# A change to a kernel

A Trainium2 kernel in raw Bass. Each change is traced through the code before it is run; then its result is given, and at the end why.

## The inputs

From the reference program:

~~~python
D_MODEL = 1024
BATCH = 1
SEQ = 512
DEPTH = 2
N_MIXERS = 2
HEAD_DIM = 64
A_Q_HEADS = 12
A_KV_HEADS = 4
A_GROUP = A_Q_HEADS // A_KV_HEADS
WINDOW = 128
BLOCK = 128
SPAN = BLOCK + 2 * WINDOW
B_HEADS = 12
GRID_W = 64
NB_ROWS_MAX = 8
NB_COLS = 16
MEM_HEADS = 4
MEM_LEN = 256
N_BUCKETS = 32
MAX_DISTANCE = 128
D_FF = -(-8 * D_MODEL // (3 * 256)) * 256
RMS_EPS = 1e-6
A_IN = (A_Q_HEADS + 2 * A_KV_HEADS + MEM_HEADS) * HEAD_DIM
B_IN = (3 * B_HEADS + MEM_HEADS) * HEAD_DIM
MIX_WIDTH = (A_Q_HEADS + MEM_HEADS) * HEAD_DIM
NEG = -1e30
DEPTH_2 = 1
DIL_GROUPS = ((128, 1), (512, 4), (2048, 16))
DIL_HEADS_PER_GROUP = 4
N_DIL_HEADS = DIL_HEADS_PER_GROUP * len(DIL_GROUPS)
N_SB_HEADS = 8
DIL_WIDTH = N_DIL_HEADS * HEAD_DIM
DIL_OUT_WIDTH = DIL_HEADS_PER_GROUP * HEAD_DIM
SB_WIDTH = N_SB_HEADS * HEAD_DIM
D_FF_2 = 4 * D_MODEL
NEG_INF = -1e30
IN_COLS = 3 * DIL_WIDTH + 3 * SB_WIDTH + 2 * D_MODEL
_drawn_inputs = setup_inputs
def setup_inputs(seed=0):
    out = dict(first_inputs(seed))
    for name, value in second_inputs(seed + 1).items():
        if name != "x":
            out[name + "_2"] = value
    return out
def setup_inputs(seed=0):
    import zlib
    import numpy as np
    out = dict(_drawn_inputs(seed))
    spreads = {}
    factors = {'sink_a': 8.0,
     'norm_mix_g_2': 8.0,
     'b_gate_2': 8.0,
     'norm_mlp_g_2': 5.097,
     'norm_final_g_2': 2.895}
    for name, (base, spread) in spreads.items():
        noise = np.random.default_rng([zlib.crc32(name.encode()), seed]).standard_normal(out[name].shape)
        drawn = base * np.exp(spread * noise) if base else spread * noise
        out[name] = __import__('jax').numpy.asarray(drawn.astype(out[name].dtype))
    for name, factor in factors.items():
        out[name] = (out[name] * factor).astype(out[name].dtype)
    return out
~~~

## The kernel

This version passes the check below. Parts that the changes do not touch are left out, as marked.

~~~python
import math
from contextlib import ExitStack
import numpy as np
import concourse.bass as bass
from concourse import mybir
P = 128
D = 1024
S = 512
DC = D // P
HD = 64
MEM = 256
FF = 2816
# ... lines 13 to 15 left out
NEG = -1e30
BIG = 3e38
N_HEADS = 12
N_SB = 8
# ... lines 20 to 27 left out
def program(nc, t, out):
# ... lines 29 to 34 left out
    def tiles_of(w, n, first=0):
# ... lines 36 to 56 left out
    v_sb = value_units(t["w_v_sb"], 2)
    gates_sb = Stage([tiles_of(t["w_gates"], 1, 2 * q + 1)[0] for q in range(DC)])
    gates = Stage([tile for q in range(DC) for tile in (
        tiles_of(t["w_gates"], 1, 2 * q) + [[(unit(t["w_up_dil"][q], 2), 0, 2)], [(unit(t["w_up_sb"][q], 4), 2, 4)]])])
# ... lines 61 to 66 left out
    with ExitStack() as ctx:
        at = [(nc.sbuf_base + 31) // 32 * 32]
        def place(name, shape, dt=F32, offset=None):
            size = 4 * int(np.prod(shape[1:]))
            if offset is None:
                offset = at[0]
                at[0] += (size + 31) // 32 * 32
            return nc.alloc_sbuf_tensor_at(name, shape, dt, offset=offset)
# ... lines 75 to 85 left out
        K = 1024
        a_hi = place("a_hi", [P, FC, S], F32R)
        a_lo = place("a_lo", [P, FC, S], F32R)
        low, high = big, big + 44 * K
# ... lines 90 to 92 left out
        v_buf = place("v_buf", [P, 4, 768], F32, high)
        prob = place("prob", [P, 3, 1280], F32, high + 12 * K)
        pt1 = place("pt1", [P, 1280], F32, high + 27 * K)
        pt_dil = place("pt_dil", [P, 4, S], F32, high + 24 * K)
        bias_dil1 = place("bias_dil1", [P, 1536], F32, low + 36 * K)
        prob_short = place("prob_short", [P, 6, S], F32, high + 12 * K)
        pt_short = place("pt_short", [P, 4, S], F32, low + 28 * K)
        bias_grid = place("bias_grid", [P, 4, 640], F32, high + 24 * K)
        grid_masks = place("grid_masks", [P, 640], F32, high + 34 * K)
# ... lines 102 to 108 stand in the diff
        hc_lo = place("hc_lo", [P, DC, S], F32R, high + 28 * K)
        mh_hi = a_hi[:, 18:22, :].rearrange("p a (b t) -> p (a b) t", b=2)
        mh_lo = a_lo[:, 18:22, :].rearrange("p a (b t) -> p (a b) t", b=2)
        o2_hi, o2_lo = a_hi[:, 16:22, :], a_lo[:, 16:22, :]
        f_in_big = place("f_in_big", [P, DC, S], F32, low)
        y_buf = place("y_buf", [P, DC, S], F32, low)
        sq_x = place("sq_x", [P, DC, S], F32, low + 8 * K)
        sq_mem = place("sq_mem", [P, DC, MEM], F32, low + 28 * K)
        bias_at = at[0]
# ... lines 118 to 124 stand in the diff
        pts_dil = [pt_dil[:, i, :] for i in range(4)]
        bias_dil = [bias_dil0, bias_dil1]
        pts_short = [pt_short[:, i, :] for i in range(4)]
# ... lines 128 to 130 left out
        col = place("col", [P, 8])
        col_mem = place("col_mem", [P, 2])
        sb_qk = place("sb_qk", [P, 4, S], F32, at[0])
        mk = place("mk", [P, 2, 2, MEM])
        mv = place("mv", [P, 2, 2, 256])
        ident = place("ident", [P, P])
# ... lines 137 to 143 stand in the diff
        eps = place("eps", [P, 1])
        low_stat = place("low_stat", [P, 4, 2, 4])
        sums = place("sums", [P, 4, 2, 4])
        den = place("den", [P, 4, 2])
        rden = place("rden", [P, 4, 2])
        one_hot = place("one_hot", [32, S], F32, high + 12 * K)
        table = place("table", [32, N_HEADS], F32, high + 14 * K)
        window = place("window", [N_HEADS, S], F32, high + 15 * K)
        toeplitz = place("toeplitz", [N_HEADS, S], F32, high + 17 * K)
        assert at[0] <= nc.sbuf_usable_end, at[0]
        ps = [ctx.enter_context(nc.psum_tensor(f"bank{i}", [P, 512], F32)) for i in range(8)]
        def sem(name):
            return ctx.enter_context(nc.semaphore(name))
        w_loaded = [sem(f"w_loaded{i}") for i in range(4)]
        w_hi_done, w_split, unit_done = sem("w_hi_done"), sem("w_split"), sem("unit_done")
        acc_read_act, merged = sem("acc_read_act"), sem("merged")
        consts_in, mem_in, table_in, gains_in = sem("consts_in"), sem("mem_in"), sem("table_in"), sem("gains_in")
        x_in = [sem(f"x_in{i}") for i in range(4)]
        consts_set, ones_set = sem("consts_set"), sem("ones_set")
        sq_done, sq_pooled, sq_summed = sem("sq_done"), sem("sq_pooled"), sem("sq_summed")
        ln_done, rstd_done, col_ready, col_read = sem("ln_done"), sem("rstd_done"), sem("col_ready"), sem("col_read")
        h_hi_done, h_ready = sem("h_hi_done"), sem("h_ready")
        hi_classed, lo_classed = sem("hi_classed"), sem("lo_classed")
        x_ready, t_done = sem("x_ready"), sem("t_done")
        acc_read_dve = sem("acc_read_dve")
        act_done, prod_done, a_hi_done, a_ready = sem("act_done"), sem("prod_done"), sem("a_hi_done"), sem("a_ready")
        table_mm, table_set, table_out = sem("table_mm"), sem("table_set"), sem("table_out")
        bias_in = [sem(f"bias_in{i}") for i in range(4)]
        bias_set, masks_in, x_turned = sem("bias_set"), sem("masks_in"), sem("x_turned")
        s_ready, s_masked, p_exp = sem("s_ready"), sem("s_masked"), sem("p_exp")
        den_done, rden_done, p_ready = sem("den_done"), sem("rden_done"), sem("p_ready")
        t_ready, pt_copied, pv_done = sem("t_ready"), sem("pt_copied"), sem("pv_done")
        o_hi_done, o_ready = sem("o_hi_done"), sem("o_ready")
# ... lines 177 to 182 stand in the diff
        def reordered(layer, dst, src):
            if layer == 0:
                return dst.rearrange("p (q r) -> p r q", q=GRID), src.rearrange("p (r q) -> p r q", q=GRID)
            return dst.rearrange("p (r q) -> p q r", q=GRID), src.rearrange("p (q r) -> p q r", q=GRID)
# ... lines 187 to 190 left out
        def classed(dst, src):
# ... lines 192 to 198 left out
        sb_q = [sb_qk[:, i, :] for i in range(4)]
        sb_k = [sq[:, 0, :], sq[:, 1, :], sq_sum[:, :], sb_key[:, :]]
# ... lines 201 to 224 left out
        def rows(half):
            return slice(64 * half, 64 * half + 64)
# ... lines 227 to 272 left out
        def dilated_steps():
            steps = []
            for p in range(2):
                for i in range(4):
# ... lines 277 to 281 left out
                    for half in range(2):
# ... lines 283 to 296 left out
                        both.append(dict(scores=scores, bias=bias_dil[half][:, b0:b0 + width], width=width,
                                         keys=width, first_key=0, sink=None, at=0))
# ... lines 299 to 308 left out
        STICK = {0: (0, 0, 0), 1: (1, 0, 512), 3: (1, 384, 896), 2: (2, 0, 1024)}
# ... lines 310 to 312 left out
        def _(sp):
            def load(u):
                src, chunks = units[u]
                if u >= 4:
                    sp.wait_ge(unit_done, u - 3)
                sp.dma_start(slot(w_raw, u), src.rearrange("p c j -> p (c j)")).then_inc(w_loaded[u % 4], 16)
            def load_x(part):
                cs = slice(2 * part, 2 * part + 2)
                sp.dma_start(xT[:, cs, :], t["xT"][:, cs, :]).then_inc(x_in[part], 16)
# ... lines 322 to 329 left out
            sp.dma_start(memT[:, :, :], t["memT"]).then_inc(mem_in, 16)
            sp.dma_start(one_hot[:, :], t["one_hot"]).then_inc(table_in, 16)
            sp.dma_start(table[:, :], t["t5_table"]).then_inc(table_in, 16)
# ... lines 333 to 339 stand in the diff
            for c in range(DC):
                sp.wait_ge(y_ready, c + 1)
                sp.dma_start(out[:, c, :], y_buf[:, c, :]).then_inc(y_out, 16)
            sp.wait_ge(y_out, 16 * DC)
        @block.gpsimd
        def _(pool):
            nc.gpsimd.memset(ones[:, :], 1.0).then_inc(ones_set, 1)
            nc.gpsimd.memset(raw[:, 1, :P], -1.0).then_inc(consts_set, 1)
# ... lines 348 to 359 left out
            def sum_kept(n, kept, width):
                pool.wait_ge(sq_summed, n)
                for c in range(1, DC):
                    pool.wait_ge(sq_done, DC * n + c + 1)
                    first = kept[:, 0, :] if c == 1 else sq_sum[:, :width]
                    if c > 1:
                        pool.wait_ge(sq_pooled, stat_count(n) + c - 1)
                    nc.gpsimd.tensor_tensor(sq_sum[:, :width], first, kept[:, c, :], ALU.add).then_inc(sq_pooled, 1)
            pool.wait_ge(h_ready, DC - 1)
            sum_kept(0, sq_x, S)
            pool.wait_ge(table_set, 1)
            pool.dma_start(t["table_scratch"], toeplitz[:, :].rearrange("h (o s) -> h o s", o=1)
# ... lines 372 to 378 stand in the diff
                before = masked[0]
                through = []
                for st in attention[phase]:
                    masked[0] += 2 * len(st.pieces)
                    if st.biased and st.last:
                        through.append(masked[0])
                ring = 1 if phase == 2 else 2
                for pair in range(len(through)):
                    if pair >= ring or before:
                        pool.wait_ge(s_masked, through[pair - ring] if pair >= ring else before)
# ... lines 389 to 402 left out
                    if phase == 1:
                        for half in range(2):
# ... lines 405 to 407 left out
                            for dst, src in ((slice(256, 448), slice(64, 256)), (slice(448, 640), slice(0, 192)),
                                             (slice(0, 256), slice(0, 256))):
                                if dst.start == 0:
                                    pool.wait_ge(bias_set, 24 + 3 * (2 * pair + half) + 2)
                                nc.gpsimd.tensor_tensor(bias_grid[:, slot, dst], table_of[:, src],
                                                        grid_masks[:, dst], ALU.add).then_inc(bias_set, 1)
            for layer in range(2):
# ... lines 415 to 420 left out
                sum_kept(3 + 4 * layer, sq_x, S)
                sum_streamed(4 + 4 * layer)
# ... lines 423 to 436 stand in the diff
        def _(act):
            act.dma_start(gains[:, :], t["gains"]).then_inc(gains_in, 16)
            ahead, side = [0], [0]
            n_x, n_prod, n_dve = [0], [0], [0]
            def hi_to(u):
                while ahead[0] <= min(u, N_UNITS - 1):
                    v = ahead[0]
                    act.wait_ge(w_loaded[v % 4], 16 * (v // 4 + 1))
                    nc.scalar.copy(slot(w_hi, v), slot(w_raw, v)).then_inc(w_hi_done, 1)
                    ahead[0] += 1
            def dense(st, read=lambda k, acc, done: None, early=0):
                for k in range(len(st.tiles)):
                    for u, _, _ in st.tiles[k]:
                        hi_to(u + 3)
                    if k == len(st.tiles) - 1:
                        hi_to(st.after(k) + 1 + early)
                    read(k, bank_of(st, side[0], k), st.after(k))
                side[0] += 1
            def values(groups, read):
                for g, us in enumerate(groups):
                    for u in us:
                        hi_to(u + 3)
                    act.wait_ge(unit_done, us[-1] + 1)
                    read(g, [ps[4 * (side[0] % 2) + kt] for kt in range(4)])
                    side[0] += 1
# ... lines 462 to 469 left out
            def statistic(n, dst, acc, width=S):
# ... lines 471 to 475 left out
                nc.scalar.activation(dst[:, :width], acc[:, :width], ACT.Ln, bias=eps[:, 0:1],
                                     scale=1.0 / D).then_inc(ln_done, 1)
# ... lines 478 to 534 left out
            def copy_output(phase, d, steps, o_hi):
# ... lines 536 to 538 left out
                dst, src = o_hi[:, steps[d].pair, :], bank_in(phase, 6 + steps[d].pair_no % 2)[:, :]
                if phase == 2:
                    dst, src = unclassed(dst, src)
# ... lines 542 to 563 left out
            masked, turned, pv = [0], [0], [0]
            logs_and_exps()
            act.wait_ge(gains_in, 16)
            for c in range(DC):
# ... lines 568 to 570 left out
                if c < 3:
                    hi_to(c)
                if c == 3:
                    for early in range(3):
                        nc.scalar.activation(sq_x[:, early, :], xT[:, early, :], ACT.Square).then_inc(sq_done, 1)
                if c >= 3:
                    nc.scalar.activation(sq_x[:, c, :], xT[:, c, :], ACT.Square).then_inc(sq_done, 1)
# ... lines 578 to 584 stand in the diff
                nc.scalar.activation(sq_mem[:, c, :], memT[:, c, :], ACT.Square).then_inc(sq_done, 1)
            def mem_values(layer):
                def read(g, accs):
                    for kt in range(2):
                        nc.scalar.activation(mv[:, layer, kt, :], accs[kt][:, :256], ACT.Copy,
                                             scale=col_mem[:, kt:kt + 1]).then_inc(acc_read_act, 1)
                return read
            def read_values(g, accs, at_=0):
                for kt in range(4):
                    nc.scalar.activation(v_buf[:, kt, 256 * g:256 * g + 256], accs[kt][:, :256], ACT.Copy,
                                         scale=col[:, at_ + kt:at_ + kt + 1]).then_inc(acc_read_act, 1)
# ... lines 596 to 603 left out
            def read_gate(k, acc, done):
                p, pair = k // 2 % 2, k // 2
# ... lines 606 to 658 left out
            turned_read = columns(6, col, 8)
            def read_classes(k, acc, done):
                if 2 <= k < 2 + DC:
                    act.wait_ge(h_hi_done, 6 * DC + k - 1)
                    nc.scalar.copy(class_major(hc_hi[:, k - 2, :]),
                                   by_class(h_hi[:, k - 2, :].bitcast(F32))).then_inc(hi_classed, 1)
                turned_read(k, acc, done)
            dense(proj_dil, read_classes)
            n_dve[0] += 18
# ... lines 668 to 675 stand in the diff
                        act.wait_ge(l_ready, s - 1)
                    for b, (c, w) in enumerate(STICK_BANKS):
                        act.wait_ge(z_ready, 3 * s + b + 1)
                        nc.scalar.activation(L[:, c:c + w], ps[3 * (s % 2) + b][:, :w], ACT.Abs).then_inc(z_abs, 1)
                    act.wait_ge(z_abs, 3 * (s + 1))
                    nc.scalar.activation(L, L, ACT.Exp, scale=-1.0).then_inc(e_done, 1)
                    act.wait_ge(e_done, s + 1)
# ... lines 683 to 702 stand in the diff
                                     bias=gains[:, G_BIAS + 8 * of + q:G_BIAS + 8 * of + q + 1]).then_inc(act_done, 1)
            def read_gates(k, acc, done):
                q, j = k // 3, k % 3
                if j == 0:
                    act.wait_ge(acc_read_dve, n_dve[0] + k + 1)
                    sigmoid(act_out[:, q % 2, :], 0, q)
                    sigmoid(gate_sb[:, q, :], 1, q)
                elif j == 2:
                    act.wait_ge(merged, q + 1)
                    nc.scalar.copy(a_hi[:, q, :], raw[:, 0, :]).then_inc(a_hi_done, 1)
# ... lines 713 to 741 left out
        def _(dve):
            ahead, side = [0], [0]
            n_h, n_prod, n_a, n_dve, n_silu, n_td, n_x = [0], [0], [0], [0], [0], [0], [0]
            def lo_to(u):
                while ahead[0] <= min(u, N_UNITS - 1):
                    v = ahead[0]
                    dve.wait_ge(w_hi_done, v + 1)
                    nc.vector.tensor_tensor(slot(w_lo, v), slot(w_raw, v), slot(w_hi, v).bitcast(F32),
                                            ALU.subtract).then_inc(w_split, 1)
                    ahead[0] += 1
            def dense(st, read=lambda k, acc, done: None, early=0):
                for k in range(len(st.tiles)):
                    for u, _, _ in st.tiles[k]:
                        lo_to(u + 3)
                    if k == len(st.tiles) - 1:
                        lo_to(st.after(k) + 1 + early)
                    read(k, bank_of(st, side[0], k), st.after(k))
                side[0] += 1
            def values(groups):
                for us in groups:
                    for u in us:
                        lo_to(u + 3)
                side[0] += len(groups)
# ... lines 765 to 806 left out
            def softmax(phase, o_hi, o_lo, beside=None, read=None):
                steps = attention[phase]
                n = len(steps)
                for s in range(n + S_LAG_V):
# ... lines 811 to 835 left out
                    if 0 <= d < n:
# ... lines 837 to 848 left out
                        for half in range(2):
                            part = prob_of(phase, d, half)[:, :steps[d].width]
                            nc.vector.tensor_scalar(part, part, rden[:, i, half:half + 1], None, ALU.mult).then_inc(p_ready, 1)
                    d = s - S_LAG_V
                    if 0 <= d < n and steps[d].last:
# ... lines 854 to 856 left out
                        dst, src = o_lo[:, st.pair, :], bank_in(phase, 6 + st.pair_no % 2)[:, :]
                        lead = o_hi[:, st.pair, :].bitcast(F32)
                        if phase == 2:
                            lead = unclassed(lead, src)[0]
                            dst, src = unclassed(dst, src)
                        nc.vector.tensor_tensor(dst, src, lead, ALU.subtract).then_inc(o_ready, 1)
# ... lines 863 to 868 left out
            def bias_load(phase, pair, half):
                return (2 * (pair % 2) + half, pair // 2 + 1) if phase == 0 else (half, 6 + pair + 1)
            for c in range(DC):
                trail(c, xT[:, c, :], h_hi[:, c, :], h_lo[:, c, :], G_MIX_PRE)
                if c < 3:
                    lo_to(c)
            n_h[0] += DC
# ... lines 876 to 884 stand in the diff
            n_h[0] += DC
            def read_proj_a(k, acc, done):
                if k == 0:
                    dve.wait_ge(rstd_done, 1)
                if 6 <= k < 8:
                    dve.wait_ge(unit_done, done)
                    for kv in range(2):
                        for half in range(2):
                            nc.vector.tensor_tensor(k_buf[rows(half), 2 * (k - 6) + kv, :], acc[rows(kv), :],
                                                    rstd[rows(kv), :], ALU.mult).then_inc(acc_read_dve, 1)
# ... lines 895 to 908 left out
            def read_gate_up(k, acc, done):
                p, pair = k // 2 % 2, k // 2
                dve.wait_ge(unit_done, done)
                dst, of = reordered(layer, (act_out, raw)[k % 2][:, p, :], acc[:, :])
# ... lines 913 to 953 left out
            def read_dilated(k, acc, done):
                dve.wait_ge(unit_done, done)
                dst, src, root = q_buf[:, k, :] if k < 6 else k2_buf[:, k - 6, :], acc[:, :], rstd[:, :]
                scale = HD ** -0.5 if k < 6 else 1.0
                def write(of, part, roots):
                    nc.vector.scalar_tensor_tensor(of, part, scale, roots, ALU.mult, ALU.mult).then_inc(acc_read_dve, 1)
                if k < 2:
                    for i in range(4):
                        tile = slice(P * i, P * i + P)
                        root_i = classed(dst[:, tile], root[:, tile])[1]
                        write(*classed(dst[:, tile], src[:, tile]), root_i)
                elif k in (6, 7):
                    write(dst, src, root)
                else:
                    write(*classed(dst, src), classed(dst, root)[1])
                if 2 <= k < 2 + DC:
                    dve.wait_ge(h_ready, 6 * DC + k - 1)
                    nc.vector.tensor_copy(class_major(hc_lo[:, k - 2, :]),
                                          by_class(h_lo[:, k - 2, :].bitcast(F32))).then_inc(lo_classed, 1)
# ... lines 973 to 1002 stand in the diff
                    nc.vector.tensor_tensor(gate_sb[:, s, :], ps[7][:, :], rstd[:, :], ALU.mult).then_inc(acc_read_dve, 1)
            n_dve[0] += DC
            def read_gates(k, acc, done):
                q, j = k // 3, k % 3
                dve.wait_ge(unit_done, done)
                if j == 0:
                    nc.vector.tensor_tensor(act_out[:, q % 2, :], acc[:, :], rstd[:, :], ALU.mult).then_inc(acc_read_dve, 1)
# ... lines 1010 to 1012 left out
                nc.vector.tensor_tensor(raw[:, j - 1, :], acc[:, :], gate, ALU.mult).then_inc(acc_read_dve, 1)
                if j == 2:
                    dve.wait_ge(acc_read_dve, n_dve[0] + k + 1)
                    nc.vector.tensor_tensor(raw[:, 0, :], raw[:, 0, :], raw[:, 1, :], ALU.add).then_inc(merged, 1)
                    dve.wait_ge(a_hi_done, n_a[0] + q + 1)
                    nc.vector.tensor_tensor(a_lo[:, q, :], raw[:, 0, :], a_hi[:, q, :].bitcast(F32),
                                            ALU.subtract).then_inc(a_ready, 1)
# ... lines 1020 to 1052 left out
        def _(pe):
# ... lines 1054 to 1087 left out
            def dense(st, rhs, reads, wait_rhs=lambda chunk: None, hooks={}):
                begin_side()
                seen = 0
                for k, i, c in chunk_order(st):
                    u, first, m = st.tiles[k][i]
                    if i == 0 and c == 0 and bank_before(st, k) >= 0:
                        s, n = reads(bank_before(st, k))
                        pe.wait_ge(s, n)
                    if c == 0:
                        pe.wait_ge(w_split, u + 1)
                    chunk = first + c
                    if k == 0:
                        wait_rhs(chunk)
                    hi, lo = rhs(chunk) if st is not gates or k % 3 == 0 else (o2_hi[:, chunk, :], o2_lo[:, chunk, :])
                    acc = bank_of(st, side[0], k)[:, :st.width]
                    cols = slice(P * c, P * c + P)
                    w1, w2 = w_hi[:, u % 4, cols], w_lo[:, u % 4, cols]
                    start, end = i == 0 and c == 0, i == len(st.tiles[k]) - 1 and c == m - 1
                    mm(acc, w1, hi, start=start, stop=False)
                    mm(acc, w1, lo, start=False, stop=False)
                    last = mm(acc, w2, hi, start=False, stop=end)
                    if c == m - 1:
                        last.then_inc(unit_done, 1)
                    if (k, chunk) in hooks:
                        hooks[k, chunk]()
            def tile_part(st, k, rhs, chunks, counted):
# ... lines 1114 to 1118 left out
                for c in chunks:
# ... lines 1120 to 1124 left out
                    last = mm(ps[7][:, :], w2, hi, start=False, stop=c == DC - 1)
                if chunks[-1] == DC - 1:
                    last.then_inc(unit_done, 1)
            def reads_of(sem_, base, counts=None):
                return lambda k: (sem_, base + (k + 1 if counts is None else sum(counts[:k + 1])))
            def value_tile(us, base, hi, lo, kt):
                keys = slice(P * kt, P * kt + P)
                for half, u in enumerate(us):
                    if kt == 0:
                        pe.wait_ge(w_split, u + 1)
                    for c in range(4):
                        cols = slice(256 * c, 256 * c + 256)
                        w1, w2 = w_hi[:, u % 4, cols], w_lo[:, u % 4, cols]
                        a1, a2 = hi[:, 4 * half + c, keys], lo[:, 4 * half + c, keys]
                        acc = ps[base + kt][:, :256]
                        mm(acc, a1, w1, start=half == 0 and c == 0, stop=False)
                        mm(acc, a1, w2, start=False, stop=False)
# ... lines 1142 to 1147 stand in the diff
                    for half, u in enumerate(us):
                        pe.wait_ge(w_split, u + 1)
                        for c in range(4):
                            cols = slice(256 * c, 256 * c + 256)
                            w1, w2 = w_hi[:, u % 4, cols], w_lo[:, u % 4, cols]
                            for kt in range(tiles):
                                keys = slice(P * kt, P * kt + P)
                                a1, a2 = hi[:, 4 * half + c, keys], lo[:, 4 * half + c, keys]
                                acc = ps[4 * (side[0] % 2) + kt][:, :256]
                                mm(acc, a1, w1, start=half == 0 and c == 0, stop=False)
                                mm(acc, a1, w2, start=False, stop=False)
                                last = mm(acc, a2, w1, start=False, stop=half == 1 and c == 3)
                        last.then_inc(unit_done, 1)
                    end_side(act=reads * tiles)
# ... lines 1162 to 1180 left out
            def turn_rms(n, src, tiles, acc, first=0, classes=False):
                def turn():
# ... lines 1183 to 1185 left out
                    for kt in range(tiles):
                        last = mm(acc[:, first + kt:first + kt + 1], src[:, P * kt:P * kt + P], ident[:, 0:1],
# ... lines 1188 to 1198 left out
            def softmax(phase, beside=None, rhs=None, after=None):
# ... lines 1200 to 1202 left out
                for s in range(n + S_LAG_V):
# ... lines 1204 to 1261 left out
                    if 0 <= d < n:
                        for half in range(2):
# ... lines 1264 to 1267 left out
                            at_ = steps[d].pieces[0][half]["first_key"]
                            for kt, (first, w) in enumerate(steps[d].blocks):
                                last = nc.tensor.transpose(bank_in(phase, 4 + turned[0] % 2)[:w, P * kt:P * kt + P],
# ... lines 1271 to 1275 left out
            scored, ready, turned, copied, heads = [0], [0], [0], [0], [0]
            def turn_table():
                pe.wait_ge(table_in, 48)
                mm(ps[4][:N_HEADS, :], table[:, :], one_hot[:, :], start=True, stop=True).then_inc(table_mm, 1)
# ... lines 1280 to 1289 left out
            for layer in range(2):
                n = 5 * layer
                old = 4 * ((side[0] + 1) % 2)
                if layer == 0:
                    n_h[0] += DC
# ... lines 1295 to 1301 stand in the diff
                    hooks = {(3, 0): turn_table, (5, 2): add_first, (8, 3): add_all(1, ps[old], MEM), (9, 3): turn_both}
                else:
                    hooks = {(5, 2): add_all(n, ps[old]), (6, 3): turn_rms(n, rstd, 4, ps[old])}
                dense(proj[layer], h, reads_of(acc_read_dve, n_dve[0], counts), wait_h, hooks)
                end_side(dve=sum(counts), lent=sum(counts[:7]))
                if layer == 0:
                    n_h[0] += DC
                    dense(mem_k[0], mh, None, wait_h)
# ... lines 1310 to 1312 left out
                if layer == 0:
                    n_h[0] += DC
                    dense(mem_k[1], mh, None, wait_h)
# ... lines 1316 to 1318 left out
                for inner in range(2):
                    n = 2 + 4 * layer + 2 * inner
                    new, old = 4 * (side[0] % 2), 4 * ((side[0] + 1) % 2)
                    last = (DC - 1, (4, 14)[inner])
# ... lines 1323 to 1343 left out
            dense(proj_dil, h, reads_of(acc_read_dve, n_dve[0], counts), wait_h,
# ... lines 1345 to 1352 left out
            for kt in range(4):
                if kt == 0:
                    pe.wait_ge(pt_copied, copied[0])
                if kt == 2:
                    pe.wait_ge(o_ready, heads[0])
                    pe.wait_ge(acc_read_dve, n_dve[0])
                value_tile(v_sb[1], 4, h_hi, h_lo, kt)
# ... lines 1360 to 1380 stand in the diff
                    z = [ps[3 * (e % 2) + b] for b in range(3)]
                    pe.wait_ge(l_ready, e + 1)
                    for b, kts in enumerate(((0,), (1, 3), (2,))):
# ... lines 1384 to 1419 stand in the diff
            new = 4 * (side[0] % 2)
            dense(w_out2, a, reads_of(x_ready, n_x[0]), wait_a(DC))
# ... lines 1422 to 1426 left out
            for hf in range(2):
                dense(mlp_in[hf], h, reads_of(acc_read_dve, n_dve[0]), wait_h if hf == 0 else (lambda c: None),
# ... lines 1429 to 1431 left out
                last = side[0]
                dense(mlp_out[hf], a, reads_of(x_ready, n_x[0]), wait_a(16),
# ... lines 1434 to 1446 left out
def _constants():
# ... lines 1448 to 1450 left out
    for q0, k0, keys in ((16, 8, 32), (0, 0, 24), (48, 40, 24)):
# ... lines 1452 to 1458 left out
    for head in range(4):
        at = 0
        for i in range(4):
            own = 32 * (i + 1)
# ... lines 1463 to 1465 left out
            for reach, seen, slope in ((back, (back >= 0) & (back <= 128), slopes[head]),
# ... lines 1467 to 1469 left out
                alibi[head, :, at:at + w] = np.where(seen, -(slope * reach.astype(np.float32)), np.float32(NEG))
                at += w
    k, m = np.arange(P)[:, None], np.arange(P)[None, :]
    return {
        "one_hot": _t5_one_hot(),
        "window": np.tile(window, (12, 1)),
# ... lines 1476 to 1482 stand in the diff
    k, n = w.shape
    return np.ascontiguousarray(w.reshape(k // P, P, n // P, P).transpose(2, 1, 0, 3))
# ... lines 1485 to 1548 left out
~~~

## The check

Each version is built for the chip and then run in the instruction-level simulator with its race detector on. The run must end, and the outputs must be finite and agree with the reference within bounds. A version can fail by a data race, a semaphore race, a deadlock, NaN or inf, wrong values, a read of memory that it has not written, or a refusal by the build. The simulator fills memory that was never written with NaN and refuses most reads of bytes that still belong to an earlier tile.

## Change 1, to the kernel above

~~~diff
--- before.py
+++ after.py
@@ -102,7 +102,6 @@
         gate_sb = place("gate_sb", [P, DC, S], F32, low)
         L_hi = place("L_hi", [P, 1280], F32R, low + 16 * K)
         L_lo = place("L_lo", [P, 1280], F32R, low + 21 * K)
-        ident_r = place("ident_r", [P, P], F32R, low + 26 * K)
         sb_key = place("sb_key", [P, S], F32, low + 29 * K)
         memT = place("memT", [P, DC, MEM], F32, high + 20 * K)
         hc_hi = place("hc_hi", [P, DC, S], F32R, high + 12 * K)
@@ -118,7 +117,10 @@
         bias_dil0 = place("bias_dil0", [P, 1536])
         at[0] += 4 * 2 * 1280 - 4 * 1536
         bias_window = place("bias_window", [P, 4, 386], F32, bias_at)
+        sb_ks = place("sb_ks", [P, 2, S], F32R, bias_at)
+        sb_qs = place("sb_qs", [P, 2, S], F32R, bias_at + 4 * K)
         sq = place("sq", [P, 2, S])
+        sb_ql = place("sb_ql", [P, 2, S], F32R, at[0])
         raw = place("raw", [P, 2, S])
         act_out = place("act_out", [P, 2, S])
         probs_short = [prob_short[:, i, :] for i in range(6)]
@@ -137,7 +139,6 @@
         ones = place("ones", [P, P])
         neg_tri = place("neg_tri", [P, P], F32R)
         neg_ones = place("neg_ones", [P, P], F32R)
-        unseen = place("unseen", [P, P], F32R)
         zero_bias = place("zero_bias", [P, MEM])
         gains = place("gains", [P, N_GAINS])
         sinks = place("sinks", [P, N_HEADS])
@@ -177,6 +178,7 @@
         z_ready, z_abs, e_done, l_done = sem("z_ready"), sem("z_abs"), sem("e_done"), sem("l_done")
         l_hi_done, l_ready, masks_rounded = sem("l_hi_done"), sem("l_ready"), sem("masks_rounded")
         l_set, l_masked, c_ready, a_exp = sem("l_set"), sem("l_masked"), sem("c_ready"), sem("a_exp")
+        a_masked, sb_hi, sb_lo, v_ready = sem("a_masked"), sem("sb_hi"), sem("sb_lo"), sem("v_ready")
         y_ready, y_out = sem("y_ready"), sem("y_out")
         def slot(tensor, u):
             return tensor[:, u % 4, :units[u][1] * P]
@@ -333,7 +335,6 @@
             sp.dma_start(window[:, :], t["window"]).then_inc(table_in, 16)
             sp.dma_start(ident[:, :], t["ident"]).then_inc(consts_in, 16)
             sp.dma_start(raw[:, 0, :P], t["neg_tri"]).then_inc(consts_in, 16)
-            sp.dma_start(raw[:, 0, P:2 * P], t["unseen"]).then_inc(consts_in, 16)
             sp.dma_start(sinks[:, :], t["sinks"]).then_inc(consts_in, 16)
             for u in range(4, N_UNITS):
                 load(u)
@@ -372,7 +373,7 @@
                            .to_broadcast([N_HEADS, 23, S])).then_inc(table_out, 16)
             sum_kept(1, sq_mem, MEM)
             pool.wait_ge(table_out, 16)
-            pool.wait_ge(consts_in, 64)
+            pool.wait_ge(consts_in, 48)
             masked = [0]
             loads = [0, 0, 0, 0]
             def biases(phase):
@@ -423,14 +424,20 @@
                 pool.wait_ge(h_ready, DC * (5, 7)[layer] - 1)
                 sum_kept(5 + 4 * layer, sq_x, S)
             biases(2)
-            for h in range(N_SB):
-                L = prob[:, h % 2, :]
-                pool.wait_ge(l_set, 3 * (h + 1))
+            def select_seen(of):
                 for kt in range(4):
                     c = STICK[kt][2]
-                    nc.gpsimd.affine_select(out=L[:, c:c + P], in_=L[:, c:c + P], compare_op=ALU.is_gt,
-                                            fill=0.0, base=0, pattern=[[1, P]],
-                                            channel_multiplier=-1).then_inc(l_masked, 1)
+                    last = nc.gpsimd.affine_select(out=of[:, c:c + P], in_=of[:, c:c + P], compare_op=ALU.is_gt,
+                                                   fill=0.0, base=0, pattern=[[1, P]], channel_multiplier=-1)
+                return last
+            for s in range(N_SB + 1):
+                if s < N_SB:
+                    pool.wait_ge(l_set, 3 * (s + 1))
+                    select_seen(prob[:, s % 2, :]).then_inc(l_masked, 1)
+                h = s - 1
+                if h >= 0:
+                    pool.wait_ge(a_exp, 3 * (h + 1))
+                    select_seen((prob[:, 2, :], pt1[:, :])[h % 2]).then_inc(a_masked, 1)
             sum_streamed(10)
             sum_streamed(11)
         @block.scalar
@@ -578,7 +585,7 @@
             hi_to(7)
             act.wait_ge(consts_set, 3)
             statistic(0, rstd, ps[4])
-            act.wait_ge(consts_in, 64)
+            act.wait_ge(consts_in, 48)
             act.wait_ge(mem_in, 16)
             for c in range(DC):
                 lead(c, memT[:, c, :], mh_hi[:, c, :], G_MEM)
@@ -668,8 +675,31 @@
             values(v_dil, read_dilated_values)
             softmax(2, o2_hi, proj_sb)
             n_dve[0] += 8
-            values(v_sb, read_values)
+            def read_value_tiles(g, us):
+                for kt in range(4):
+                    if kt < 3:
+                        act.wait_ge(v_ready, 3 * g + kt + 1)
+                    else:
+                        act.wait_ge(unit_done, us[-1] + 1)
+                    nc.scalar.activation(v_buf[:, kt, 256 * g:256 * g + 256], ps[4 * g + kt][:, :256], ACT.Copy,
+                                         scale=col[:, kt:kt + 1]).then_inc(acc_read_act, 1)
+            def round_qk(h):
+                c, own, other = h // 2, rows(h % 2), rows(1 - h % 2)
+                if h >= 2:
+                    act.wait_ge(z_ready, 3 * (h - 1))
+                nc.scalar.copy(sb_ks[own, h % 2, :], sb_k[c][own, :]).then_inc(sb_hi, 1)
+                nc.scalar.copy(sb_qs[own, h % 2, :], sb_q[c][own, :]).then_inc(sb_hi, 1)
+                nc.scalar.copy(sb_qs[other, h % 2, :], sb_q[c][own, :]).then_inc(sb_hi, 1)
+            act.wait_ge(acc_read_dve, n_dve[0])
+            round_qk(0)
+            hi_to(v_sb[0][-1] + 3)
+            read_value_tiles(0, v_sb[0])
+            hi_to(v_sb[1][0] + 3)
+            read_value_tiles(1, v_sb[1])
+            side[0] += 2
             for s in range(N_SB + 2):
+                if s + 1 < N_SB:
+                    round_qk(s + 1)
                 if s < N_SB:
                     L = prob[:, s % 2, :]
                     if s >= 2:
@@ -683,20 +713,18 @@
                     for c, w in STICK_BANKS:
                         nc.scalar.activation(L[:, c:c + w], L[:, c:c + w], ACT.Ln, bias=1.0).then_inc(l_done, 1)
                     hi_to(gates_sb.after(s) + 2)
+                if s % 2 and s >= 3:
+                    pair = (s - 3) // 2
+                    act.wait_ge(pv_done, pv[0] + pair + 1)
+                    nc.scalar.copy(o2_hi[:, 2 + pair, :], ps[6][:, :]).then_inc(o_hi_done, 1)
                 h = s - 1
                 if 0 <= h < N_SB:
                     A = (prob[:, 2, :], pt1[:, :])[h % 2]
                     if h >= 2:
-                        act.wait_ge(pv_done, pv[0] + h - 1)
+                        act.wait_ge(pv_done, pv[0] + h // 2)
                     for b, (c, w) in enumerate(STICK_BANKS):
                         act.wait_ge(c_ready, 3 * h + b + 1)
                         nc.scalar.activation(A[:, c:c + w], ps[3 * (h % 2) + b][:, :w], ACT.Exp).then_inc(a_exp, 1)
-                h = s - 2
-                if h >= 0:
-                    half = h % 2
-                    act.wait_ge(pv_done, pv[0] + h + 1)
-                    nc.scalar.copy(o2_hi[rows(half), 2 + h // 2, :], ps[6][rows(half), :]).then_inc(o_hi_done, 1)
-            pv[0] += N_SB
             n_dve[0] += DC
             def sigmoid(gate, of, q):
                 nc.scalar.activation(gate, gate, ACT.Sigmoid,
@@ -876,9 +904,9 @@
             lo_to(7)
             dve.wait_ge(table_mm, 1)
             nc.vector.tensor_tensor(toeplitz[:, :], ps[4][:N_HEADS, :], window[:, :], ALU.add).then_inc(table_set, 1)
-            dve.wait_ge(consts_in, 64)
+            dve.wait_ge(consts_in, 48)
             dve.wait_ge(consts_set, 3)
-            for dst, src in ((neg_tri, raw[:, 0, :P]), (unseen, raw[:, 0, P:2 * P]), (neg_ones, raw[:, 1, :P])):
+            for dst, src in ((neg_tri, raw[:, 0, :P]), (neg_ones, raw[:, 1, :P])):
                 nc.vector.tensor_copy(dst[:, :], src).then_inc(masks_rounded, 1)
             for c in range(DC):
                 trail(c, memT[:, c, :], mh_hi[:, c, :], mh_lo[:, c, :], G_MEM)
@@ -973,30 +1001,40 @@
             dense(proj_dil, read_dilated)
             n_dve[0] += 18
             values(v_dil)
-            nc.vector.tensor_copy(ident_r[:, :], ident[:, :]).then_inc(masks_rounded, 1)
             softmax(2, o2_hi, o2_lo, proj_sb, read_qk(range(4), lambda k: sb_q[k] if k < 4 else sb_k[k - 4]))
             n_dve[0] += 8
-            values(v_sb)
+            def remainders(h):
+                c, own, other = h // 2, rows(h % 2), rows(1 - h % 2)
+                dve.wait_ge(sb_hi, 3 * h + 1)
+                nc.vector.tensor_tensor(sb_ks[other, h % 2, :], sb_k[c][own, :], sb_ks[own, h % 2, :].bitcast(F32),
+                                        ALU.subtract).then_inc(sb_lo, 1)
+                dve.wait_ge(sb_hi, 3 * h + 2)
+                nc.vector.tensor_tensor(sb_ql[own, h % 2, :], sb_q[c][own, :], sb_qs[own, h % 2, :].bitcast(F32),
+                                        ALU.subtract).then_inc(sb_lo, 1)
+            remainders(0)
+            lo_to(v_sb[1][0] + 3)
+            side[0] += 2
             for s in range(N_SB + 2):
+                if s + 1 < N_SB:
+                    remainders(s + 1)
                 if s < N_SB:
                     L = prob[:, s % 2, :]
                     for b, (c, w) in enumerate(STICK_BANKS):
                         dve.wait_ge(l_done, 3 * s + b + 1)
                         nc.vector.scalar_tensor_tensor(L[:, c:c + w], ps[3 * (s % 2) + b][:, :w], 0.0,
                                                        L[:, c:c + w], ALU.max, ALU.add).then_inc(l_set, 1)
-                    dve.wait_ge(l_masked, 4 * (s + 1))
+                    dve.wait_ge(l_masked, s + 1)
                     if s:
                         dve.wait_ge(c_ready, 3 * s)
                     nc.vector.tensor_copy(L_hi[:, :], L).then_inc(l_hi_done, 1)
                     dve.wait_ge(l_hi_done, s + 1)
                     nc.vector.tensor_tensor(L_lo[:, :], L, L_hi[:, :].bitcast(F32), ALU.subtract).then_inc(l_ready, 1)
-                h = s - 2
-                if h >= 0:
+                if s % 2 and s >= 3:
+                    pair = (s - 3) // 2
                     o_count[0] += 1
                     dve.wait_ge(o_hi_done, o_count[0])
-                    r = rows(h % 2)
-                    nc.vector.tensor_tensor(o2_lo[r, 2 + h // 2, :], ps[6][r, :],
-                                            o2_hi[r, 2 + h // 2, :].bitcast(F32), ALU.subtract).then_inc(o_ready, 1)
+                    nc.vector.tensor_tensor(o2_lo[:, 2 + pair, :], ps[6][:, :], o2_hi[:, 2 + pair, :].bitcast(F32),
+                                            ALU.subtract).then_inc(o_ready, 1)
                 if s < N_SB:
                     lo_to(gates_sb.after(s) + 2)
                     dve.wait_ge(unit_done, gates_sb.after(s))
@@ -1142,6 +1180,8 @@
                         last = mm(acc, a2, w1, start=False, stop=half == 1 and c == 3)
                     if kt == 3:
                         last.then_inc(unit_done, 1)
+                    elif half:
+                        last.then_inc(v_ready, 1)
             def values(groups, hi, lo, tiles, reads=1):
                 for g, us in enumerate(groups):
                     begin_side()
@@ -1295,7 +1335,7 @@
                 counts = [1] * 6 + [4] * 2 + [1] * 2 if layer == 0 else [1] * 14
                 def turn_both():
                     pe.wait_ge(rstd_done, 2)
-                    pe.wait_ge(consts_in, 64)
+                    pe.wait_ge(consts_in, 48)
                     turn_rms(0, rstd, 4, ps[old])()
                     turn_rms(1, rstd_mem, 2, ps[old], 8)()
                 if layer == 0:
@@ -1360,21 +1400,39 @@
             end_side(act=4)
             wait_reads((n_act[0], n_dve[0], 0))
             end_side(act=4)
-            pe.wait_ge(masks_rounded, 4)
-            for s in range(N_SB + 2):
+            def stick_values(pair):
+                pe.wait_ge(a_masked, 2 * pair + 2)
+                if pair:
+                    pe.wait_ge(o_ready, heads[0] + pair)
+                for kt in range(4):
+                    src = STICK[kt][2]
+                    for half in range(2):
+                        A, e = (prob[:, 2, :], pt1[:, :])[half], 2 * pair + half
+                        last = mm(ps[6][rows(half), P * kt:], v_buf[:, kt, 64 * e:64 * e + 64],
+                                  A[:, src:src + S - P * kt], start=kt == 0, stop=kt == 3, skip_group_check=True)
+                last.then_inc(pv_done, 1)
+            pe.wait_ge(masks_rounded, 2)
+            for s in range(N_SB + 1):
                 if s < N_SB:
                     z = [ps[3 * (s % 2) + b] for b in range(3)]
-                    c, r = s // 2, rows(s % 2)
+                    own = rows(s % 2)
                     if s >= 2:
                         pe.wait_ge(a_exp, 3 * (s - 1))
+                    pe.wait_ge(sb_hi, 3 * (s + 1))
+                    pe.wait_ge(sb_lo, 2 * (s + 1))
                     for b, kts in enumerate(((0,), (1, 3), (2,))):
                         for kt in kts:
                             _, col, _ = STICK[kt]
-                            last = mm(z[b][:, col:col + S - P * kt], sb_k[c][r, P * kt:P * kt + P],
-                                      sb_q[c][r, P * kt:], start=kt != 3, stop=False, skip_group_check=True)
+                            keys, acc = slice(P * kt, P * kt + P), z[b][:, col:col + S - P * kt]
+                            mm(acc, sb_ks[:, s % 2, keys], sb_qs[:, s % 2, P * kt:], start=kt != 3, stop=False,
+                               skip_group_check=True)
+                            last = mm(acc, sb_ks[own, s % 2, keys], sb_ql[own, s % 2, P * kt:], start=False,
+                                      stop=False, skip_group_check=True)
                         last.then_inc(z_ready, 1)
                     if s == 0:
                         wait_reads((n_act[0], 0, 0))
+                    if s % 2 and s >= 3:
+                        stick_values((s - 3) // 2)
                     tile_part(gates_sb, s, h, range(4), n_dve[0])
                 e = s - 1
                 if 0 <= e < N_SB:
@@ -1384,36 +1442,26 @@
                         for kt in kts:
                             _, col, at_ = STICK[kt]
                             for part in (L_hi, L_lo):
-                                mm(z[b][:, col:col + S - P * kt], neg_tri[:, :], part[:, at_:at_ + S - P * kt],
-                                   start=False, stop=False, skip_group_check=True)
+                                last = mm(z[b][:, col:col + S - P * kt], neg_tri[:, :], part[:, at_:at_ + S - P * kt],
+                                          start=False, stop=kt == 3, skip_group_check=True)
                             for later in range(kt + 1, 4):
                                 w = S - P * later
                                 first = col + P * (later - kt)
                                 src = STICK[later][2]
                                 for part in (L_hi, L_lo):
-                                    mm(z[b][:, first:first + w], neg_ones[:, :], part[:, src:src + w],
-                                       start=False, stop=False, skip_group_check=True)
-                            last = mm(z[b][:, col:col + P], ident_r[:, :], unseen[:, :], start=False, stop=False,
-                                      skip_group_check=True)
+                                    last = mm(z[b][:, first:first + w], neg_ones[:, :], part[:, src:src + w],
+                                              start=False, stop=later == 3 and part is L_lo, skip_group_check=True)
                         last.then_inc(c_ready, 1)
                 if s < N_SB:
                     tile_part(gates_sb, s, h, range(4, DC), n_dve[0])
-                e = s - 2
-                if e >= 0:
-                    A = (prob[:, 2, :], pt1[:, :])[e % 2]
-                    pe.wait_ge(a_exp, 3 * (e + 1))
-                    if e >= 2:
-                        pe.wait_ge(o_ready, heads[0] + e - 1)
-                    for kt in range(4):
-                        src = STICK[kt][2]
-                        last = mm(ps[6][rows(e % 2), P * kt:], v_buf[:, kt, 64 * e:64 * e + 64],
-                                  A[:, src:src + S - P * kt], start=kt == 0, stop=kt == 3, skip_group_check=True)
-                    last.then_inc(pv_done, 1)
-            heads[0] += N_SB
-            pe.wait_ge(o_ready, heads[0])
             n_dve[0] += DC
             freed[-1] = (n_act[0], n_dve[0], n_x[0])
-            dense(gates, h, reads_of(acc_read_dve, n_dve[0]))
+            pe.wait_ge(a_exp, 3 * (N_SB - 1))
+            def last_pair():
+                stick_values(N_SB // 2 - 1)
+                heads[0] += N_SB // 2
+            dense(gates, h, reads_of(acc_read_dve, n_dve[0]),
+                  hooks={(0, DC - 1): last_pair, (1, 1): lambda: pe.wait_ge(o_ready, heads[0])})
             n_a[0] += DC
             end_side(dve=3 * DC)
             old = 4 * ((side[0] + 1) % 2)
@@ -1476,7 +1524,6 @@
         "grid_masks": np.concatenate(masks, axis=1),
         "alibi": alibi,
         "ident": np.eye(P, dtype=np.float32),
-        "unseen": np.where(k >= m, np.float32(NEG), np.float32(0)).astype(np.float32),
         "neg_tri": np.where(k >= m, -1.0, 0.0).astype(np.float32),
     }
 def _tiles(w):
~~~

### Trace

1. The hunks in order:
- `ident_r` is dropped. `sb_ks` and `sb_qs` go at `bias_at` and +4K. `sb_ql` shares the offset of `raw`.
- `unseen` and its DMA go. New semaphores are `a_masked, sb_hi, sb_lo, v_ready`.
- `consts_in` waits go from 64 to 48 on four engines.
- Pool: `select_seen` runs on L and now also on A. `l_masked` rises once per head.
- Act: values are read per tile, `round_qk` is added, and output copies go by pair.
- DVE: `remainders` is added, `l_masked` is waited at s + 1, and output remainders go by pair.
- PE: `v_ready` is added. Scores are F32R products with K = 128 and K = 64. `stick_values` goes by pair, the mask product is removed, and the last pair sits in a gates hook.

2. Space. From `bias_at`, the region spans 6144 + 10240 - 6144 = 10240 bytes. `sb_ks` is 2*512*4 = 4096 bytes and `sb_qs` ends at 8192, which fits. `sb_ql` (4096) exactly covers `raw`. The allocation pointer only shrinks, through `unseen`.

3. Is bias data live when `sb_ks` is first written? Act calls `round_qk(0)` after its own `softmax(2,...)`, whose exps follow the masked scores. The exact wait lies in left-out lines. It then waits `acc_read_dve >= n_dve[0]`, which covers the eight q/k tiles. `raw` is not named in the shown part of that phase. Its next writer is `read_gates`, behind `unit_done` of gates tiles that PE issues after the last score product, and matmuls complete in program order.

4. Constants. Three DMAs remain on `consts_in`: ident, neg_tri, sinks, giving 48. DVE rounds two masks, and PE waits `masks_rounded` 2. No printed use of `unseen` or `ident_r` remains.

5. Score arithmetic. For head h, `sb_ks` holds k_hi in own rows and k_lo in other rows. `sb_qs` holds q_hi in both. The K = 128 product is k_hi q_hi + k_lo q_hi, and the second adds k_hi q_lo over own rows. All 128 rows of the first pair are written, and of `sb_ql` only own rows are read. Both subtract inputs start at the same partition, so the Trainium skill's warning on two SBUF inputs in different quadrants does not apply. Outputs are F32R from Act and DVE.

6. Counts for these buffers. `round_qk` raises `sb_hi` three times and DVE waits 3h+1 and 3h+2, the own copies. `sb_lo` rises twice. PE at s waits 3(s+1) and 2(s+1): 3/2, then 12/8 at s = 3, and 24/16 at s = 7. Reuse at h = 2 waits `z_ready` 3, head 0 finished; at h = 7 it waits 18, heads 0 to 5. DVE's overwrite follows that through `sb_hi`.

7. Value tiles. `elif half` raises `v_ready` at kt 0, 1, 2, so group 0 gives 1..3 and group 1 gives 4..6, matching `3 * g + kt + 1`. Could Act overwrite `v_buf` while dilated products read it? Act starts only after its softmax, whose last output copy needs the last product; that wait is left out, but the copied data is that product's. z(0) uses banks 0-2 after the wait between the two `end_side(act=4)`, and z(1) on banks 3-5 follows the `s == 0` wait.

8. Weight progress. Call v0 the first v_sb unit. Act and DVE reach v0+5 before the loop. PE needs v0+3 for the values and v0+4 for gates_sb tile 0. Loading v0+5 needs unit v0+1 finished, which `value_tile(v_sb[0], ...)` raises at kt 3. No cycle follows.

9. First trips. s = 0: Act copies heads 0 and 1, DVE makes both remainders, PE scores head 0, Pool selects L, and DVE waits `l_masked` 1. s = 1: PE scores head 1, accumulates head 0 and raises `c_ready` to 3. Act exps head 0, and Pool raises `a_masked` to 1. s = 2: PE waits `a_exp` 3, and Pool selects head 2's L and then head 1's A, `a_masked` 2.

10. Middle trip s = 3. PE raises `z_ready` to 12, then `stick_values(0)` waits `a_masked` 2, already reachable. Act waits `pv_done` pv+1, copies row 2 of `o2_hi`, then exps head 2 behind pv+1. DVE waits `c_ready` 9, from e = 2 in the same PE trip, which needs only `l_ready` 3. It then takes `o_hi_done`. At s = 5, PE's pair 1 needs `a_masked` 4 and `o_ready` heads+1, both from earlier trips.

11. End. s = 7 issues pair 2. s = 8 accumulates head 7. PE waits `a_exp` 21, freeing banks 0-2. Act's two value sides leave the parity where it started, banks 0-3 by `ps[4 * g + kt]`. The hook at (0, 7) waits `a_masked` 8, which Pool gives at trip 8 from `a_exp` 24; Act needs only pv+3 there. Act and DVE trip 9 handle pair 3. The first gates tile needs weights already split at trip 7. Hook (1, 1) waits `o_ready` before k = 2 reads rows 2 to 5. `chunk_order` is left out; the hook order is not contradicted by what is printed. `o_count` and `heads` both grow by four.

12. Does one increment cover four selects? Pool takes instructions FIFO per core, and the Trainium skill's GPSIMD page says completion needs all eight cores with writes drained. Each core finishes its earlier selects first, so the fourth's increment covers all. The four blocks at 0, 512, 1024 and 896 are disjoint.

13. PSUM flags. Bank 1: kt 1 starts, kt 3 does not and overwrites cleared columns 384-511, then its q_lo product adds. The Trainium skill's PSUM page says the last flag has no effect, so the new stop values change no data. In `stick_values`, halves write partitions 0-63 and 64-127, separate quadrants, so each start clears only its own. Bank 6 is reused after `o_ready`.

14. Values without the mask product. For k >= m, L is zeroed, so A first becomes about exp(z) and is then replaced by 0 through select, not through multiplication. Can exp(z) reach inf? The threshold is z near 88.7. `norm_mix_g_2` is multiplied by 8, which scales q and k both, so z by 64. The base gain and projection spread are not printed, so this cannot be closed numerically. An inf would be erased before PE reads it, though a check on written values could see it. Seen entries stay at most about 1.

15. Weighing. Counts, reuse and masking agree on every trip traced. The riskiest new access is PE reading A after Pool's rewrite, closed by `pe.wait_ge(a_masked, 2 * pair + 2)`. The open danger is a transient inf in the unmasked diagonal exp. No printed line makes it certain. The forecast is a pass, with E as the leading alternative.

Verdict before the run: it passes the check (chance of passing: 62 in 100).

### Result

The version produced NaN or inf.

~~~text
NonfiniteError: dt.float32@bank0_set:[[512, 128], [1, 512]]_acted has 226 nonfinite elements, 0.3448486328125%
~~~

## Trying a fix

Steps 14 and 15 found it: `bank0_set`, `[[512, 128], [1, 512]]`, is the whole of `ps[0]`, read by the `ACT.Exp` of an even head; the 226 nonfinite elements are overflowed diagonal exps. The exponent must be lowered before the exp, since `select_seen` comes after it.

~~~diff
--- before.py
+++ after.py
@@ -103,4 +103,5 @@
         L_hi = place("L_hi", [P, 1280], F32R, low + 16 * K)
         L_lo = place("L_lo", [P, 1280], F32R, low + 21 * K)
+        ident_r = place("ident_r", [P, P], F32R, low + 26 * K)
         sb_key = place("sb_key", [P, S], F32, low + 29 * K)
         memT = place("memT", [P, DC, MEM], F32, high + 20 * K)
@@ -1002,4 +1003,5 @@
             n_dve[0] += 18
             values(v_dil)
+            nc.vector.tensor_scalar(ident_r[:, :], ident[:, :], -NEG, None, ALU.mult).then_inc(masks_rounded, 1)
             softmax(2, o2_hi, o2_lo, proj_sb, read_qk(range(4), lambda k: sb_q[k] if k < 4 else sb_k[k - 4]))
             n_dve[0] += 8
@@ -1412,5 +1414,5 @@
                                   A[:, src:src + S - P * kt], start=kt == 0, stop=kt == 3, skip_group_check=True)
                 last.then_inc(pv_done, 1)
-            pe.wait_ge(masks_rounded, 2)
+            pe.wait_ge(masks_rounded, 3)
             for s in range(N_SB + 1):
                 if s < N_SB:
@@ -1442,4 +1444,6 @@
                         for kt in kts:
                             _, col, at_ = STICK[kt]
+                            mm(z[b][:, col:col + P], ident_r[:, :], neg_tri[:, :], start=False, stop=False,
+                               skip_group_check=True)
                             for part in (L_hi, L_lo):
                                 last = mm(z[b][:, col:col + S - P * kt], neg_tri[:, :], part[:, at_:at_ + S - P * kt],
~~~

`ident_r` times `neg_tri` adds about -1e30 exactly where k >= m, after `l_ready` and before `c_ready`, in all four diagonal blocks, so their exp is 0. The 512 bytes at `low + 26 * K` end before `sb_key`, and `masks_rounded` reaches 3. The new scaled write into F32R is a small risk. A fault in the new pair order or in the shared offsets of `sb_ks` and `sb_ql` could still have been hidden. Chance of passing: 80 in 100.

The patched version passed the check.

The run confirms that lowering the diagonal scores before the exponential cures the fault for the check; the patched version was not run on a chip. It gives up part of the change: a mask product returns, in `ident_r` and `neg_tri`, though `unseen` and its load stay out. Pool's select on A now finds zeros already and is spare. Placed before `z_ready`, the product would zero L's unseen entries too.

## Why change 1 failed

The deciding rule comes from the check: the result of an activation may not be nonfinite either, even where a later instruction replaces it. Before the change, the product of `ident_r` and `unseen`, issued ahead of `c_ready`, protected these lines: it took the scores of unseen keys to about -1e30 before Act's `ACT.Exp` read them.

In the code each possible inf lies in a block that Pool's select fills with 0, and PE waits on `a_masked` before it reads A.

On a chip. Only the checker objects to this; by the code and the pages no harm to the result on a chip follows (not run).

The trace in hindsight. Step 14 asked the right question: "Can exp(z) reach inf? The threshold is z near 88.7", and noted that "a check on written values could see it". It left the size of z open because "The base gain and projection spread are not printed". Step 15 turned that into a pass because "No printed line makes it certain".

An estimate was possible. If the base gain is near 1 and projections of normalised rows have entries near unit size, the factor of 8 gives q and k entries near 8. A 64-term dot product scaled by `HD ** -0.5` then spreads by about 64. The lower triangle of one diagonal block, diagonal included, holds 8256 unseen entries, so values above 88.7 were to be expected. The 226 in the message are 2.7% of them.

The stated check also fails a version for NaN or inf as such, so erasing it later gave no cover.

To carry over. When an additive mask ahead of an exponential is replaced by a select after it, bound the unmasked argument with the real input scales against 88.7. Count a transient inf as a failure if the check inspects intermediates.
